# A change to a kernel

A Trainium2 kernel in raw Bass. Each change is traced through the code before it is run; then its result is given, and at the end why.

## The inputs

From the reference program:

~~~python
D_MODEL = 1024
BATCH = 1
SEQ = 512
DEPTH = 2
GRID_W = 64
HEAD_DIM = 64
QBLK = 128
EPS = 1e-6
NEG_INF = -1e30
ROPE_THETA = 10000.0
A_HEADS = 4
A_WIN_R = 8
A_WIN_C = 16
A_COL_BLK = 16
A_KEY_COLS = 32
B_HEADS = 4
B_KV_HEADS = 2
B_WINDOW = 128
T5_BUCKETS = 32
T5_MAX_DIST = 128
C_HEADS = 4
C_KV_HEADS = 2
D_HEADS = 4
D_Q_LORA = 256
D_KV_LORA = 128
D_NOPE = 64
D_ROPE = 32
D_V = 64
N_BRANCH = 4
BRANCH_W = 256
D_FF = ((8 * D_MODEL + 3 * 256 - 1) // (3 * 256)) * 256
A_W = A_HEADS * HEAD_DIM
B_QW = B_HEADS * HEAD_DIM
B_KVW = B_KV_HEADS * HEAD_DIM
C_QW = C_HEADS * HEAD_DIM
C_KVW = C_KV_HEADS * HEAD_DIM
IN_SPLITS = (A_W, A_W, A_W, B_QW, B_KVW, B_KVW, C_QW, C_KVW, C_KVW,
             D_Q_LORA, D_KV_LORA, D_ROPE, N_BRANCH * D_MODEL)
IN_WIDTH = sum(IN_SPLITS)
kernel_name = 'hybrid_gated_encoder_block'
_drawn_inputs = setup_inputs
def setup_inputs(seed: int = 0) -> dict:
    key = jax.random.key(seed)
    ks = jax.random.split(key, 20)
    f32 = jnp.float32
    def nrm(k, shape, scale):
        return jax.random.normal(k, shape, f32) * scale
    def gain(k, shape):
        return 1.0 + 0.05 * jax.random.normal(k, shape, f32)
    return {
        'x': nrm(ks[0], (BATCH, SEQ, D_MODEL), 1.0),
        'w_in': nrm(ks[1], (DEPTH, D_MODEL, IN_WIDTH), D_MODEL ** -0.5),
        'a_rpb': nrm(ks[2], (DEPTH, A_HEADS, 2 * A_WIN_R - 1, 2 * A_WIN_C - 1), 0.5),
        'b_sink': nrm(ks[3], (DEPTH, B_HEADS), 1.0),
        't5_bias': nrm(ks[4], (T5_BUCKETS, B_HEADS), 0.5),
        'c_q_norm': gain(ks[5], (DEPTH, HEAD_DIM)),
        'c_k_norm': gain(ks[6], (DEPTH, HEAD_DIM)),
        'd_q_norm': gain(ks[7], (DEPTH, D_Q_LORA)),
        'd_kv_norm': gain(ks[8], (DEPTH, D_KV_LORA)),
        'd_w_q_up': nrm(ks[9], (DEPTH, D_Q_LORA, D_HEADS * (D_NOPE + D_ROPE)), D_Q_LORA ** -0.5),
        'd_w_kv_up': nrm(ks[10], (DEPTH, D_KV_LORA, D_HEADS * (D_NOPE + D_V)), D_KV_LORA ** -0.5),
        'w_branch': nrm(ks[11], (DEPTH, N_BRANCH, BRANCH_W, D_MODEL), BRANCH_W ** -0.5),
        'w_out': nrm(ks[12], (DEPTH, D_MODEL, D_MODEL), D_MODEL ** -0.5),
        'ln_pre_mix': gain(ks[13], (DEPTH, D_MODEL)),
        'ln_post_mix': gain(ks[14], (DEPTH, D_MODEL)),
        'ln_pre_ffn': gain(ks[15], (DEPTH, D_MODEL)),
        'ln_post_ffn': gain(ks[16], (DEPTH, D_MODEL)),
        'ffn_w_gu': nrm(ks[17], (DEPTH, D_MODEL, 2 * D_FF), D_MODEL ** -0.5),
        'ffn_w_down': nrm(ks[18], (DEPTH, D_FF, D_MODEL), D_FF ** -0.5),
    }
def setup_inputs(seed=0):
    import zlib
    import numpy as np
    out = dict(_drawn_inputs(seed))
    spreads = {}
    factors = {'b_sink': 8.0, 'c_q_norm': 3.47, 'c_k_norm': 3.959, 'd_q_norm': 2.903}
    for name, (base, spread) in spreads.items():
        noise = np.random.default_rng([zlib.crc32(name.encode()), seed]).standard_normal(out[name].shape)
        drawn = base * np.exp(spread * noise) if base else spread * noise
        out[name] = __import__('jax').numpy.asarray(drawn.astype(out[name].dtype))
    for name, factor in factors.items():
        out[name] = (out[name] * factor).astype(out[name].dtype)
    return out
~~~

## The kernel

This version passes the check below. Parts that the changes do not touch are left out, as marked.

~~~python
from contextlib import ExitStack
import numpy as np
import concourse.bass as bass
from concourse import mybir
ALU = mybir.AluOpType
ACT = mybir.ActivationFunctionType
AX = mybir.AxisListType
F32 = mybir.dt.float32
F32R = mybir.dt.float32r
I32 = mybir.dt.int32
P = 128
DM = 1024
KD = DM // P
S = 512
NT = S // P
L = 2
HD = 64
GRID_W, ROWS = 64, 8
# ... lines 19 to 22 left out
QL, KVL, ROPE, DQK = 256, 128, 32, 96
ROPE_THETA = 10000.0
BR = "DABC"
W_IN_AT = dict(Aq=0, Ak=256, Av=512, Bq=768, Bkv=1024, Cq=1280, Ckv=1536, Dlat=1792, gates=2208)
N_LAT = W_IN_AT["gates"] - W_IN_AT["Dlat"]
# ... lines 28 to 43 left out
Y0 = {b: 16 * i + 8 for i, b in enumerate(BR)}
# ... lines 45 to 47 left out
N_MAIN = DOWNM0 + KD
WORK = []
for _b in BR:
    WORK += dict(D=["Dlat0", "Dlat1", "Dlat2"] + [f"Dq{t}" for t in range(NT)] + [f"Dkv{t}" for t in range(NT)],
                 A=["Aq0", "Aq1", "Ak0", "Ak1", "Av0", "Av1"], B=["Bq0", "Bq1", "Bk", "Bv"],
                 C=["Cq0", "Cq1", "Ck", "Cv"])[_b]
    WORK += [("score", _b, h, t) for h in range(4) for t in range(NT)]
WORK_AT = {n: i for i, n in enumerate(WORK)}
N_WORK = len(WORK)
TURN = [("stat", "pre_mix"), ("spread", "pre_mix")]
for _b in BR:
    TURN += dict(D=[("latent", c) for c in range(3)] + [(x, h) for h in range(4) for x in ("Dq", "Dk")],
                 B=["Bv0", "Bv1"], C=[("C", c) for c in range(3)]).get(_b, [])
    TURN += [("prob", _b, h, k) for h in range(4) for k in range(NT)]
for _n in ("post_mix", "pre_ffn", "post_ffn"):
# ... lines 63 to 70 stand in the diff
    SPLIT += dict(D=[("latent", c) for c in range(3)] + [("V", "D", t) for t in range(NT)]
                  + [(x, h) for h in range(4) for x in ("Dq", "Dk")],
                  A=["Aq0", "Aq1", "Ak0", "Ak1"] + [("V", "A", t) for t in range(NT)],
                  B=["Bq0", "Bq1", "Bk"] + [("V", "B", t) for t in range(NT)],
                  C=[("V", "C", t) for t in range(NT)] + [("C", c) for c in range(3)])[_b]
# ... lines 76 to 83 left out
COPY = [f"Dlat{t}" for t in range(NT)] + [f"Dq{t}" for t in range(NT)] + [f"Dk{t}" for t in range(NT)] + ["Cq0", "Cq1", "Ck"]
COPY_AT = {n: i for i, n in enumerate(COPY)}
# ... lines 86 to 102 stand in the diff
def banded(b):
    return b in "AB"
# ... lines 105 to 119 left out
BIAS_X = 512
# ... lines 121 to 124 left out
def at(l, per_layer, n):
    return l * per_layer + n
def view(ap, dims):
    return bass.AP(tensor=ap.tensor, offset=ap.offset, ap=[list(ap.ap[0])] + [list(d) for d in dims])
def program(nc, stream, x_in, const_in, params_in, rpb_in, t5_in, hot_in, out):
# ... lines 130 to 133 left out
    base = (nc.sbuf_base + 31) // 32 * 32
# ... lines 135 to 138 left out
    K = 1024
    x = sb("x", [P, KD, S], F32, 0)
    h_hi = sb("h_hi", [P, KD, S], F32R, 16 * K)
    h_lo = sb("h_lo", [P, KD, S], F32R, 32 * K)
# ... lines 143 to 145 left out
    Z = 96 * K
    gates = sb("gates", [P, KD, S], F32, Z)
    merged = sb("merged", [P, KD, S], F32, Z + 16 * K)
# ... lines 149 to 153 left out
    yt = sb("yt", [P, 2, S], F32, Z + 52 * K)
    QT, KT = Z + 56 * K, Z + 72 * K
# ... lines 156 to 161 left out
    d_tm = sb("d_tm", [P, NT, 416], F32, QT)
    d_sq = sb("d_sq", [P, NT, 384], F32, QT + 6656)
# ... lines 164 to 175 left out
    t5_row = sb("t5_row", [4, BIAS_X], F32, QT + 4 * K)
    V = Z + 88 * K
# ... lines 178 to 187 left out
    r_all = sb("r_all", [P, S], F32, at_params + (4 * N_PARAM + 31) // 32 * 32 + 320)
    def scratch(name, offset):
# ... lines 190 to 196 stand in the diff
        return const[:, CONST[name][0]:CONST[name][1]]
    def param(name, j=0, n=1):
# ... lines 199 to 202 left out
    r_in, r_out, r_tmp = tiny[:, 0:24], tiny[:, 24:48], tiny[:, 48:72]
    r_token = tiny[:, 72:76]
# ... lines 205 to 208 left out
    with ExitStack() as ctx:
        def psum(name):
            return ctx.enter_context(nc.psum_tensor(name, [P, 512], F32))
        def sem(name):
            return ctx.enter_context(nc.semaphore(name))
        main = [psum(f"main{i}") for i in range(2)]
        work = [psum(f"work{i}") for i in range(3)]
        turn = [psum(f"turn{i}") for i in range(2)]
        pv = psum("pv")
# ... lines 218 to 224 left out
        main_done = sem("main_done")
# ... lines 226 to 228 left out
        pv_done = sem("pv_done")
        hi_done = sem("hi_done")
        lo_done = sem("lo_done")
        copied = sem("copied")
# ... lines 233 to 236 left out
        tanh_done = sem("tanh_done")
        y_used = sem("y_used")
        merged_done = sem("merged_done")
        squared = sem("squared")
        kept_done = sem("kept_done")
# ... lines 242 to 248 stand in the diff
        gate_scaled = sem("gate_scaled")
        summed = sem("summed")
        factor_done = sem("factor_done")
        scaled = sem("scaled")
        x_dve = sem("x_dve")
        x_pool = sem("x_pool")
# ... lines 255 to 264 left out
        t5_mm = sem("t5_mm")
        t5_copied = sem("t5_copied")
        t5_ready = sem("t5_ready")
        rpb_sem = sem("rpb_sem")
        rpb_in_place = sem("rpb_in_place")
# ... lines 270 to 276 left out
        def _(sp):
            sp.dma_start(hot[:, :], hot_in).then_inc(t5_loaded, 16)
            sp.dma_start(t5[:, :], t5_in).then_inc(t5_loaded, 16)
            def load(l, n, slot, size):
                sp.wait_ge(piece_split, l * NP_ + n + 1)
                src = stream[bass.ds(l * NP_ + n, 1), :, 0:size].rearrange("a p c -> (a p) c")
                sp.dma_start(raw[:, slot, 0:size], src).then_inc(piece_in[slot], 16)
            sp.dma_start(const[:, :], const_in).then_inc(loaded, 16)
            with sp.Fori(0, L) as l:
# ... lines 286 to 289 left out
                        load(l, 2 * i + s, s, 2048)
                with sp.Fori(DOWN0 // 2, NP_ // 2) as i:
# ... lines 292 to 303 stand in the diff
                pool.sem_inc(waited, 1)
                pool.tensor_scalar(w_hi[:, slot, 0:size], raw[:, slot, 0:size], 1.0, 0.0, ALU.mult, ALU.add).then_inc(piece_hi, 1)
# ... lines 306 to 312 left out
            def free_after(l, n):
# ... lines 314 to 320 left out
                if name.startswith("out"):
                    return main_done, at(l, N_MAIN, WOUT0 + 2 * int(name[3:]) + 2 + 1)
                if name.startswith("gate"):
                    return main_done, at(l, N_MAIN, GATE0[name[4]] + 2 * int(name[5]) + 2 + 1)
# ... lines 325 to 339 stand in the diff
                    for s in range(2):
                        split(l, (2 * i + s, i), s, 2048, (main_done, at(l, N_MAIN, (2 * i + s - OUT0) * 2 + WOUT0 - 2 + 1)))
                for n in (DOWN0, DOWN0 + 1):
                    split(l, n, n % 2, KH * P, (main_done, at(l, N_MAIN, (n - OUT0) * 2 + WOUT0 - 2 + 1)))
# ... lines 344 to 349 stand in the diff
            pe.wait_ge(t5_loaded, 32)
            pe.matmul(work[0][0:4, :], t5[:, :], hot[:, :], start=True, stop=True).then_inc(t5_mm, 1)
            pe.wait_ge(t5_copied, 1)
# ... lines 353 to 359 left out
            def wait_split(l, name):
                pe.wait_ge(lo_done, at(l, N_SPLIT, SPLIT_AT[name] + 1))
# ... lines 362 to 390 left out
            def wait_turn(l, t):
# ... lines 392 to 403 left out
                elif n in ("Bv0", "Bv1"):
                    wait_split(l, ("V", "B", 2 * int(n[2]) + 1))
                else:
                    wait_split(l, n)
            def mean_square(l, name):
                sc, t = scratch_of[name], TURN_AT[("stat", name)]
                wait_turn(l, t)
                def tile(sq, first, last):
                    for tt in range(NT):
                        mm = pe.matmul(turn[t % 2][:, tt:tt + 1], sq[:, P * tt:P * tt + P], mean,
# ... lines 414 to 426 stand in the diff
            def spread(l, name):
                t = TURN_AT[("spread", name)]
                wait_turn(l, t)
                pe.wait_ge(factor_done, at(l, 4, NORMS.index(name) + 1))
# ... lines 431 to 433 left out
            def gate_steps(l, b, point):
                before = GATE_POINTS[b][point - 1] if point else 0
                for s in range(before, GATE_POINTS[b][point]):
                    j, k, which = s // STEPS, s % STEPS // 3, s % 3
                    m = GATE0[b] + j
                    if s % STEPS == 0:
                        wait_main(l, m)
                        if j % 2 == 0:
                            wait_piece(l, PIECE[f"gate{b}{j // 2}"])
                    slot = PIECE[f"gate{b}{j // 2}"] % 2
                    col = 256 * k + P * (j % 2)
                    w = (w_lo if which == 2 else w_hi)[:, slot, col:col + P]
                    mm = pe.matmul(main[m % 2][:, :], w, (h_lo if which == 1 else h_hi)[:, k, :],
                                   start=(s % STEPS == 0), stop=(s % STEPS == STEPS - 1))
                    if s % STEPS == STEPS - 1:
                        mm.then_inc(main_done, 1)
# ... lines 450 to 483 left out
            def head(l, b, h):
                (q_h, q_l), (k_h, k_l) = queries(b, h), keys(b, h)
                for t in range(NT):
                    w = WORK_AT[("score", b, h, t)]
                    ks = window(b, t)
# ... lines 489 to 493 left out
                def turn_prob(k):
# ... lines 495 to 497 left out
                    pe.wait_ge(prob_done, at(l, 64, 16 * BR.index(b) + 4 * h + qs[-1] + 1))
                    for q in qs:
                        a = P * (k - window(b, q)[0])
# ... lines 501 to 506 stand in the diff
                    v = slice(HD * (h % 2), HD * (h % 2) + P)
# ... lines 508 to 510 left out
                    if h % 2 == 1 and k == NT - 1:
                        mm.then_inc(pv_done, 1)
# ... lines 513 to 522 left out
                turn_prob(3)
# ... lines 524 to 529 stand in the diff
                for d in range(KD):
                    m = Y0[b] + d
# ... lines 532 to 538 left out
                    mm.then_inc(main_done, 1)
            with pe.Fori(0, L) as l:
# ... lines 541 to 556 left out
                gate_steps(l, "D", 0)
                spread(l, "pre_mix")
                gate_steps(l, "D", 1)
# ... lines 560 to 562 left out
                gate_steps(l, "D", 2)
# ... lines 564 to 580 left out
                gate_steps(l, "D", 3)
# ... lines 582 to 586 left out
                        gate_steps(l, "D", 4 + 2 * h + i)
# ... lines 588 to 596 left out
                for j in range(2):
# ... lines 598 to 604 stand in the diff
                for j in range(2):
# ... lines 606 to 609 left out
                pe.wait_ge(feature_done, at(l, len(FEATURE), FEATURE.index("Bv") + 1))
                for j in range(2):
# ... lines 612 to 618 stand in the diff
                by_token(l, "Cq0", PIECE["Cq"], (0, 1), 0, 256, 256)
# ... lines 620 to 623 left out
                gate_steps(l, "C", 0)
# ... lines 625 to 630 stand in the diff
                    head(l, "C", h)
                branch_out(l, "C")
                with pe.Fori(0, 2) as i:
                    for s in range(2):
                        pe.wait_ge(piece_split, l * NP_ + 2 * i + (OUT0 + s + 3))
                        for j in range(2):
                            m = 2 * s + j
                            if m < 2:
                                pe.wait_ge(y_used, at(l, 4 * KD, 3 * KD + 6 + m + 1))
                            pe.wait_ge(kept_done, l * 2 * KD + 4 * i + m + 1)
                            for k in range(KD):
                                if m == 0:
                                    wait_split(l, ("merged", k))
                                a = 256 * k + P * j
                                mm = three(main[m % 2][:, :], w_hi[:, s, a:a + P], w_lo[:, s, a:a + P],
                                           h_hi[:, k, :], h_lo[:, k, :], k == 0, k == KD - 1)
# ... lines 647 to 656 stand in the diff
                            a = 256 * k + P * j
                            mm = three(ffn_bank[s][j][:, :], w_hi[:, s, a:a + P], w_lo[:, s, a:a + P],
                                       h_hi[:, k, :], h_lo[:, k, :], k == 0, k == KD - 1)
# ... lines 660 to 671 stand in the diff
                        gate_up(i, s, (0,))
                        gate_up(i, s, (1,))
# ... lines 674 to 689 left out
        def _(act):
# ... lines 691 to 696 left out
            def wait_work_done(l, name):
                act.wait_ge(work_done, at(l, N_WORK, WORK_AT[name] + 1))
            copies = iter(COPY)
            def copy(l, name, dst, src):
                assert next(copies) == name
                act.activation(dst, src, ACT.Copy).then_inc(copied, 1)
            def keep(l, name):
                i, sc, kept = NORMS.index(name), scratch_of[name], kept_of[name]
                m0 = WOUT0 if name == "post_mix" else DOWNM0
# ... lines 706 to 727 stand in the diff
                for j in gate_tiles(b, point):
                    act.wait_ge(gate_scaled, at(l, 4 * KD, KD * BR.index(b) + j + 1))
                    act.activation(gates[:, j, :], gates[:, j, :], ACT.Tanh, scale=0.5).then_inc(tanh_done, 1)
            def value_parts(l, b, t, src, scale=1.0):
                hi(l, ("V", b, t), value_place(v_hi, b, t), src, scale)
            def head(l, b, h):
# ... lines 734 to 750 left out
                if h % 2:
                    act.wait_ge(pv_done, at(l, 9, 1 + 2 * BR.index(b) + h // 2 + 1))
                    dst, src = o_hi[:, h // 2, :], pv[:, :]
# ... lines 754 to 759 stand in the diff
            act.wait_ge(t5_copied, 1)
            act.dma_start(t5_first, t5_row[:, :]).then_inc(t5_sem, 16)
            act.wait_ge(loaded, 16)
            with act.Fori(0, L) as l:
# ... lines 764 to 768 left out
                mixer_input(l)
# ... lines 770 to 785 stand in the diff
                gate_tanh(l, "D", 0)
# ... lines 787 to 851 left out
                for j in range(3):
                    wait_turn_done(l, ("C", j))
                    src = turn[TURN_AT[("C", j)] % 2][:, :]
                    if j < 2:
# ... lines 856 to 861 stand in the diff
                    act.wait_ge(merged_done, at(l, 3 * KD, 2 * KD + d + 1))
                    hi(l, ("merged", d), h_hi[:, d, :], merged[:, d, :], 0.5)
                keep(l, "post_mix")
                ffn_input(l)
                with act.Fori(0, KF // 2) as i:
                    for s in range(2):
                        act.wait_ge(ffn_scaled, l * KF + 2 * i + s + 3)
                        act.activation(ffn_t[:, s, :], ffn_g[:, s, :], ACT.Tanh, scale=0.5).then_inc(ffn_tanh, 1)
                        act.wait_ge(ffn_full, l * KF + 2 * i + s + 1)
                        act.sem_inc(waited, 1)
                        act.activation(act_hi[:, bass.ds(2 * i + s, 1), :].rearrange("p a s -> p (a s)"), ffn_g[:, s, :],
                                       ACT.Copy).then_inc(hi_done, 1)
                keep(l, "post_ffn")
        @block.vector
# ... lines 876 to 886 stand in the diff
                ins.then_inc(chain, 1)
# ... lines 888 to 890 left out
            def lo(l, name, dst, src, part, scale=None, after=None):
                assert next(splits) == name
                dve.wait_ge(hi_done, at(l, N_SPLIT, SPLIT_AT[after or name] + 1))
                if scale is None:
                    dve.tensor_tensor(dst, src, part.bitcast(F32), ALU.subtract).then_inc(lo_done, 1)
                else:
                    dve.scalar_tensor_tensor(out=dst, in0=src, scalar=scale, in1=part.bitcast(F32),
                                             op0=ALU.mult, op1=ALU.subtract).then_inc(lo_done, 1)
            def feature_tile(l, name, in_order=False):
                n = FEATURE.index(name)
                dve.wait_ge(work_done, at(l, N_WORK, WORK_AT[name] + 1))
                dst, src, factors = feature[:, n % 4, :], work[WORK_AT[name] % 3][:, :], r_all[:, :]
                if in_order:
                    dst, src, factors = in_sequence(dst), in_blocks(src), in_blocks(factors)
                dve.tensor_tensor(dst, src, factors, ALU.mult).then_inc(feature_done, 1)
            def gate_scale(l, b, point):
                for j in gate_tiles(b, point):
                    if j == 0 and b != BR[0]:
                        dve.wait_ge(y_used, at(l, 4 * KD, KD * BR.index(b)))
                    m = GATE0[b] + j
                    dve.wait_ge(main_done, at(l, N_MAIN, m + 2))
                    dve.tensor_tensor(gates[:, j, :], main[m % 2][:, :], r_all[:, :], ALU.mult).then_inc(gate_scaled, 1)
            def root(l, n, last=None):
                v, y, t = r_in[:, 0:n], r_out[:, 0:n], r_tmp[:, 0:n]
                step(l, dve.tensor_scalar(y.bitcast(I32), v.bitcast(I32), -0.5, float(0x5F3759DF), ALU.mult, ALU.add))
                for i in range(3):
# ... lines 917 to 919 left out
                    if i == 2 and last is not None:
                        e.then_inc(last, 1)
# ... lines 922 to 928 stand in the diff
                    dve.wait_ge(squared, at(l, 4 * KD, KD * i + d + 1))
# ... lines 930 to 936 stand in the diff
                dve.wait_ge(turn_done, at(l, N_TURN, t + 1))
                step(l, dve.tensor_scalar(r_in[:, 0:NT], turn[t % 2][:, 0:NT], EPS, None, ALU.add))
# ... lines 939 to 944 left out
                return turn[TURN_AT[("spread", name)] % 2][:, :]
# ... lines 946 to 951 stand in the diff
            def output_factor(l, name):
# ... lines 953 to 960 stand in the diff
                    dve.tensor_tensor(x[:, d, :], x[:, d, :], kept[:, d, :], ALU.add).then_inc(x_dve, 1)
            def wait_work_done(l, name):
                dve.wait_ge(work_done, at(l, N_WORK, WORK_AT[name] + 1))
            def value_parts(l, b, t, src, scale=None):
                last = dict(A=t | 1, B=t | 1, D=t).get(b, NT - 1)
                lo(l, ("V", b, t), value_place(v_lo, b, t), src, value_place(v_hi, b, t), scale, after=("V", b, last))
            def window_bias(l, h):
                a, blocks = 0, ((1, 2), (0, 3), (0, 2))
                for v, (b0, nb) in enumerate(blocks):
                    src = view(rpb[:, h, 16 * b0:], [[16, nb], [RPB_ROW, ROWS], [1, 16]])
                    mask = view(c("maskA")[:, 48 * v + 16 * b0:], [[16, nb], [0, ROWS], [1, 16]])
                    dst = bias_a[:, h % 2, a:a + nb * P].rearrange("p (b r c) -> p b r c", r=ROWS, c=16)
                    step(l, dve.tensor_tensor(dst, src, mask, ALU.add))
                    a += nb * P
            def head(l, b, h):
# ... lines 976 to 1014 left out
                if h % 2:
                    j = h // 2
                    dst, src, part = o_lo[:, j, :], pv[:, :], o_hi[:, j, :]
# ... lines 1018 to 1049 stand in the diff
                cos, sin = (c(n).rearrange("p (t c) -> p t c", t=NT) for n in ("cosD", "sinD"))
                k1, k2 = d_tm[:, :, 384:400], d_tm[:, :, 400:416]
# ... lines 1052 to 1082 left out
                gate_outputs(l, "D")
                for n, (dst, part, scale) in enumerate(((qa_lo[:, 0, :], qa_hi[:, 0, :], HD ** -0.5), (qa_lo[:, 1, :], qa_hi[:, 1, :], HD ** -0.5),
# ... lines 1085 to 1090 stand in the diff
                    for a in range(2):
                        src = work[WORK_AT[f"Av{t // 2}"] % 3][:, 256 * (t % 2) + P * a:256 * (t % 2) + P * a + P]
                        e = dve.scalar_tensor_tensor(out=value_place(v_lo, "A", t)[:, a], in0=src.rearrange("p (c d) -> p c d", d=HD),
# ... lines 1094 to 1102 stand in the diff
                for n, (dst, part, scale) in enumerate(((qa_lo[:, 0, :], qa_hi[:, 0, :], HD ** -0.5), (qa_lo[:, 1, :], qa_hi[:, 1, :], HD ** -0.5),
                                                        (ka_lo[:, 0, :], ka_hi[:, 0, :], None))):
# ... lines 1105 to 1140 left out
                for j in range(3):
                    src = turn[TURN_AT[("C", j)] % 2][:, :]
                    if j < 2:
# ... lines 1144 to 1156 stand in the diff
                token_factor(l, "pre_ffn")
                step(l, dve.tensor_copy(r_ffn[:, :], factor("pre_ffn")))
                dve.sem_inc(waited, 1)
                with dve.Fori(0, KF // 2) as i:
                    for s in range(2):
                        n = l * KF + 2 * i + s
                        gate_bank, up_bank = ffn_bank[s]
                        dve.wait_ge(main_done, l * N_MAIN + 4 * i + (GUM0 + 2 * s + 2))
# ... lines 1165 to 1167 left out
                        dve.scalar_tensor_tensor(out=ffn_g[:, s, :], in0=ffn_t[:, s, :], scalar=1.0, in1=ffn_g[:, s, :],
                                                 op0=ALU.add, op1=ALU.mult).then_inc(ffn_gate, 1)
                        dve.wait_ge(ffn_gate, n + 1)
                        dve.wait_ge(main_done, l * N_MAIN + 4 * i + (GUM0 + 2 * s + 3))
                        dve.tensor_tensor(ffn_t[:, s, :], up_bank[:, :], r_ffn[:, :], ALU.mult).then_inc(ffn_up, 1)
                        dve.wait_ge(ffn_up, n + 3)
                        dve.scalar_tensor_tensor(out=ffn_g[:, s, :], in0=ffn_g[:, s, :], scalar=0.5, in1=ffn_t[:, s, :],
                                                 op0=ALU.mult, op1=ALU.mult).then_inc(ffn_full, 1)
                        dve.wait_ge(hi_done, l * N_SPLIT + 2 * i + (ACT0 + s + 1))
                        j = bass.ds(2 * i + s, 1)
# ... lines 1178 to 1185 stand in the diff
        k, n = w.shape
        return w.reshape(k // P, P, n).transpose(1, 0, 2).reshape(P, -1)
# ... lines 1188 to 1253 left out
def kernel(x, w_in, a_rpb, b_sink, t5_bias, c_q_norm, c_k_norm, d_q_norm, d_kv_norm, d_w_q_up, d_w_kv_up,
# ... lines 1255 to 1282 left out
    args = [nc.dram_tensor(n, a.shape, F32, kind="ExternalInput").ap() for n, a in arrays.items()]
    args.append(nc.dram_tensor("out", (P, KD, S), F32, kind="ExternalOutput").ap())
# ... lines 1285 to 1289 left out
~~~

## The check

Each version is built for the chip and then run in the instruction-level simulator with its race detector on. The run must end, and the outputs must be finite and agree with the reference within bounds. A version can fail by a data race, a semaphore race, a deadlock, NaN or inf, wrong values, a read of memory that it has not written, or a refusal by the build. The simulator fills memory that was never written with NaN and refuses most reads of bytes that still belong to an earlier tile. The race detector takes semaphore waits and drains, with what follows from them, as order. Queue order serves between TensorE's matmuls and transposes, except in the row-tile case below; on another engine it does not order a compute instruction's write after an earlier compute instruction's read, whatever the distance. It also counts as data races, when nothing orders them, two engines on one PSUM bank and 32-partition quadrant, reads included; two matmuls from different row tiles of one tiling mode into one bank and quadrant; and two Pool instructions in which different Q7 cores both read or both write the same 16 partitions, the cores being counted from each operand's start partition. A wait on an engine's compute instruction covers its earlier compute instructions. Most reads of SBUF or PSUM bytes last written under another tensor's name are refused, padding included.

## Change 1, to the kernel above

~~~diff
--- before.py
+++ after.py
@@ -63,8 +63,9 @@
     TURN += [("stat", _n), ("spread", _n)]
 TURN_AT = {n: i for i, n in enumerate(TURN)}
 N_TURN = len(TURN)
-X_BY_DVE = 3
-N_X = X_BY_DVE + KD
+MIX_DVE, FFN_DVE = 3, 5
+N_X = MIX_DVE + KD
+X0 = KD - FFN_DVE
 NORMS = ["pre_mix", "post_mix", "pre_ffn", "post_ffn"]
 SPLIT = [("h", "pre_mix", d) for d in range(KD)]
 for _b in BR:
@@ -86,17 +87,19 @@
 N_COPY = len(COPY)
 FEATURE = ["Aq0", "Aq1", "Ak0", "Ak1", "Bq0", "Bq1", "Bk", "Bv"]
 STEPS = 3 * KD
-GATE_BEFORE = dict(D=[24, 48, 48, 72, 73, 75, 76, 78, 79, 81, 82, 84], A=[0], B=[0], C=[72])
+GATE_BEFORE = dict(D=[24, 48, 48, 72, 73, 75, 76, 78, 79, 81, 82, 84], A=[0], B=[0], C=[58, 63, 67, 72])
 def gate_points(b):
+    a_b = (9, 9, 9, 9, 3, 3, 3, 3, 0), (8, 8, 8, 8, 3, 3, 2, 2, 6)
+    heads, last = dict(A=a_b, B=a_b, D=((3, 3, 3, 6, 3, 3, 2, 4, 0), (3, 3, 2, 5, 2, 2, 2, 2, 6)),
+                       C=((3, 3, 3, 8, 3, 3, 3, 4, 0), (3, 3, 3, 5, 3, 2, 2, 3, 6)))[b]
     points = list(GATE_BEFORE[b])
-    for _ in range(4):
-        for n in dict(A=(9, 9, 9, 9, 3, 3, 3, 3), B=(9, 9, 9, 9, 3, 3, 3, 3), D=(3, 3, 3, 6, 3, 3, 2, 4), C=(3, 3, 3, 8, 3, 3, 3, 4))[b]:
-            points.append(points[-1] + n)
+    for n in 3 * heads + last:
+        points.append(points[-1] + n)
     assert points[-1] == 8 * STEPS
     return points
 GATE_POINTS = {b: gate_points(b) for b in BR}
 def gate_point(b, h, n):
-    return len(GATE_BEFORE[b]) + 8 * h + n
+    return len(GATE_BEFORE[b]) + 9 * h + n
 def gate_tiles(b, point):
     before = GATE_POINTS[b][point - 1] if point else 0
     return range(before // STEPS, GATE_POINTS[b][point] // STEPS)
@@ -190,7 +193,7 @@
         return dict(sq=sb(f"sq_{name}", [P, 2, S], F32, offset), sum=sb(f"sum_{name}", [P, S], F32, offset + 4 * K))
     norm_z, norm_h = scratch("z", Z + 16 * K), scratch("h", 32 * K)
     norm_f = dict(sq=sb("sq_f", [P, KD, S], F32, Z + 40 * K), sum=sb("sum_f", [P, S], F32, Z + 56 * K))
-    scratch_of = dict(pre_mix=norm_z, post_mix=norm_z, pre_ffn=norm_f, post_ffn=norm_h)
+    scratch_of = dict(pre_mix=norm_f, post_mix=norm_z, pre_ffn=norm_f, post_ffn=norm_h)
     kept_h = sb("kept_h", [P, KD, S], F32, 16 * K)
     kept_of = dict(post_mix=gates, post_ffn=kept_h)
     def c(name):
@@ -242,7 +245,7 @@
         recip_done = sem("recip_done")
         params_in_place = sem("params_in_place")
         lat_half = sem("lat_half")
-        sq_added = sem("sq_added")
+        lat_squared = sem("lat_squared")
         token_ready = sem("token_ready")
         mix_factor = sem("mix_factor")
         feature_done = sem("feature_done")
@@ -292,12 +295,15 @@
                     for s in range(2):
                         load(l, 2 * i + s, s, KH * P)
             for d in range(0, KD, 2):
-                sp.wait_ge(x_dve, L * N_X + d + 2)
+                sp.wait_ge(x_dve, at(L, N_X, X0 + min(d + 2, FFN_DVE)))
+                if d + 2 > FFN_DVE:
+                    sp.wait_ge(x_pool, at(L, KD, d + 2 - FFN_DVE))
                 sp.dma_start(out[:, d:d + 2, :], x[:, d:d + 2, :]).then_inc(stored, 16)
             sp.wait_ge(stored, 16 * KD // 2)
         @block.gpsimd
         def _(pool):
             pool.sem_inc(piece_split, 2)
+            pool.sem_inc(x_pool, X0)
             def split(l, n, slot, size, freed):
                 pool.wait_ge(piece_in[slot], l * (8 * NP_) + (n // 2 if isinstance(n, int) else n[1]) * 16 + 16)
                 pool.wait_ge(*freed)
@@ -325,15 +331,9 @@
                 return main_done, at(l, N_MAIN, Y0[name[6]] + KD + 1)
             with pool.Fori(0, L) as l:
                 split(l, 0, 0, PIECES[0][1], (main_done, at(l, N_MAIN, 1)))
-                sq, total = norm_z["sq"], norm_z["sum"][:, :]
-                for d in range(1, KD):
-                    if d > 1:
-                        pool.wait_ge(sq_added, at(l, KD - 1, d - 1))
-                    pool.wait_ge(squared, at(l, 4 * KD, d + 1))
-                    pool.tensor_tensor(total, sq[:, 0, :] if d == 1 else total, sq[:, d % 2, :], ALU.add).then_inc(sq_added, 1)
                 for n in range(1, GU0 + 2):
                     split(l, n, n % 2, PIECES[n][1], free_after(l, n - 2) if n >= 2 else (main_done, at(l, N_MAIN, 1)))
-                for d in range(X_BY_DVE, KD):
+                for d in range(MIX_DVE, KD):
                     pool.wait_ge(scaled, at(l, 2 * KD, d + 1))
                     pool.tensor_tensor(x[:, d, :], x[:, d, :], gates[:, d, :], ALU.add).then_inc(x_pool, 1)
                 with pool.Fori(GU0 // 2 + 1, DOWN0 // 2) as i:
@@ -344,6 +344,9 @@
                 with pool.Fori(DOWN0 // 2 + 1, NP_ // 2) as i:
                     split(l, (2 * i, i), 0, KH * P, (down_half, l * KD + i - DOWN0 // 2))
                     split(l, (2 * i + 1, i), 1, KH * P, (main_done, at(l, N_MAIN, DOWNM0 + i - DOWN0 // 2 + 1)))
+                for i, d in enumerate(range(FFN_DVE, KD)):
+                    pool.wait_ge(scaled, at(l, 2 * KD, KD + i + 1))
+                    pool.tensor_tensor(x[:, d, :], x[:, d, :], kept_h[:, d, :], ALU.add).then_inc(x_pool, 1)
         @block.tensor
         def _(pe):
             pe.sem_inc(main_done, 1)
@@ -414,13 +417,13 @@
                                        start=first and tt == 0, stop=last, skip_group_check=True)
                     return mm
                 if name == "pre_mix":
-                    pe.wait_ge(sq_added, at(l, KD - 1, KD - 1))
+                    pe.wait_ge(summed, at(l, 4 * KD - 2, KD))
                     tile(sc["sum"][:, :], True, True).then_inc(turn_done, 1)
                 elif name == "pre_ffn":
-                    pe.wait_ge(summed, at(l, 3 * KD - 2, 2 * KD - 1))
+                    pe.wait_ge(summed, at(l, 4 * KD - 2, 3 * KD - 1))
                     tile(sc["sum"][:, :], True, True).then_inc(turn_done, 1)
                 else:
-                    pe.wait_ge(summed, at(l, 3 * KD - 2, KD - 1 if name == "post_mix" else 3 * KD - 2))
+                    pe.wait_ge(summed, at(l, 4 * KD - 2, 2 * KD - 1 if name == "post_mix" else 4 * KD - 2))
                     tile(sc["sum"][:, :], True, False)
                     pe.wait_ge(squared, at(l, 4 * KD, KD * (NORMS.index(name) + 1)))
                     tile(sc["sq"][:, 1, :], False, True).then_inc(turn_done, 1)
@@ -501,6 +504,8 @@
                         mm = pe.transpose(turn[t % 2][:, P * q:P * q + P], prob[:, q, a:a + P], ident)
                     mm.then_inc(turn_done, 1)
                 def values(k):
+                    if h == 0 and k == 0:
+                        wait_split(l, ("V", b, NT - 1))
                     qs = [q for q in range(NT) if k in window(b, q)]
                     a, z = P * qs[0], P * (qs[-1] + 1)
                     wait_split(l, ("prob", b, h, k))
@@ -524,6 +529,7 @@
                 gate_steps(l, b, gate_point(b, h, 7))
                 values(2)
                 values(3)
+                gate_steps(l, b, gate_point(b, h, 8))
             def branch_out(l, b):
                 n = PIECE[f"branch{b}"]
                 wait_piece(l, n)
@@ -598,7 +604,7 @@
                     by_token(l, f"Av{j}", PIECE["Av"], (2 * j, 2 * j + 1), 0, 256, 256)
                 for h in range(4):
                     if h == 0:
-                        wait_split(l, ("V", "A", NT - 1))
+                        wait_split(l, "Ak1")
                     head(l, "A", h)
                 branch_out(l, "A")
                 wait_piece(l, PIECE["Bq"])
@@ -612,7 +618,7 @@
                     turn_tiles(l, f"Bv{j}", [feature[:, 3, P * t:P * t + P] for t in (2 * j, 2 * j + 1)])
                 for h in range(4):
                     if h == 0:
-                        wait_split(l, ("V", "B", NT - 1))
+                        wait_split(l, "Bk")
                     head(l, "B", h)
                 branch_out(l, "B")
                 wait_piece(l, PIECE["Cq"])
@@ -625,6 +631,7 @@
                 for j in range(3):
                     pe.wait_ge(c_ready, at(l, 1, 1))
                     turn_tiles(l, ("C", j), [c_tm[:, t, P * j:P * j + P] for t in range(NT)])
+                    gate_steps(l, "C", 1 + j)
                 for h in range(4):
                     if h == 0:
                         wait_split(l, ("C", 2))
@@ -647,10 +654,10 @@
                             mm.then_inc(main_done, 1)
                 mean_square(l, "post_mix")
                 spread(l, "post_mix")
-                def gate_up(i, s, js, first=False):
-                    for j in js:
+                def gate_up(i, s, js, ks=range(KD), first=False):
+                    for j in js if ks[0] == 0 else ():
                         pe.wait_ge(ffn_up if j else ffn_scaled, l * KF + 2 * i + s + 1)
-                    for k in range(KD):
+                    for k in ks:
                         if first:
                             wait_split(l, ("h", "pre_ffn", k))
                         for j in js:
@@ -660,12 +667,14 @@
                             if k == KD - 1:
                                 mm.then_inc(main_done, 1)
                 wait_piece(l, GU0)
-                gate_up(0, 0, (0, 1), True)
+                gate_up(0, 0, (0, 1), first=True)
                 wait_piece(l, GU0 + 1)
-                gate_up(0, 1, (0,))
+                gate_up(0, 1, (0,), range(2))
                 mean_square(l, "pre_ffn")
-                gate_up(0, 1, (1,))
+                gate_up(0, 1, (0,), range(2, KD))
+                gate_up(0, 1, (1,), range(1))
                 spread(l, "pre_ffn")
+                gate_up(0, 1, (1,), range(1, KD))
                 with pe.Fori(1, KF // 2) as i:
                     for s in range(2):
                         pe.wait_ge(piece_split, l * NP_ + 2 * i + (GU0 + s + 3))
@@ -706,22 +715,22 @@
                 for d in range(KD):
                     act.wait_ge(main_done, at(l, N_MAIN, m0 + d + 2))
                     if d >= 2:
-                        act.wait_ge(summed, at(l, 3 * KD - 2, (0 if name == "post_mix" else 2 * KD - 1) + d - 1))
+                        act.wait_ge(summed, at(l, 4 * KD - 2, (KD if name == "post_mix" else 3 * KD - 1) + d - 1))
                     act.activation(sc["sq"][:, d % 2, :], main[d % 2][:, :], ACT.Square).then_inc(squared, 1)
                     act.activation(kept[:, d, :], main[d % 2][:, :], ACT.Copy, scale=param(name, d)).then_inc(kept_done, 1)
             def mixer_input(l):
                 for d in range(KD):
-                    act.wait_ge(x_dve, at(l, N_X, d + 1))
+                    act.wait_ge(x_dve, at(l, N_X, X0 + d + 1 if d < FFN_DVE else N_X))
+                    if d >= FFN_DVE:
+                        act.wait_ge(x_pool, at(l, KD, d - FFN_DVE + 1))
                     hi(l, ("h", "pre_mix", d), h_hi[:, d, :], x[:, d, :], param("pre_mix", d))
-                    if d >= 2:
-                        act.wait_ge(sq_added, at(l, KD - 1, max(1, d - 2)))
-                    act.activation(norm_z["sq"][:, d % 2, :], x[:, d, :], ACT.Square).then_inc(squared, 1)
+                    act.activation(norm_f["sq"][:, d, :], x[:, d, :], ACT.Square).then_inc(squared, 1)
             def ffn_input(l):
                 for d in range(KD):
-                    if d < X_BY_DVE:
-                        act.wait_ge(x_dve, at(l, N_X, KD + d + 1))
+                    if d < MIX_DVE:
+                        act.wait_ge(x_dve, at(l, N_X, N_X + d + 1))
                     else:
-                        act.wait_ge(x_pool, at(l, KD - X_BY_DVE, d - X_BY_DVE + 1))
+                        act.wait_ge(x_pool, at(l, KD, X0 + d - MIX_DVE + 1))
                     hi(l, ("h", "pre_ffn", d), h_hi[:, d, :], x[:, d, :], param("pre_ffn", d))
                     act.activation(norm_f["sq"][:, d, :], x[:, d, :], ACT.Square).then_inc(squared, 1)
             def gate_tanh(l, b, point):
@@ -754,6 +763,7 @@
                     if b == "B":
                         dst, src = in_blocks(dst), in_sequence(src)
                     hi(l, ("o", b, h // 2), dst, src)
+                gate_tanh(l, b, gate_point(b, h, 8))
             act.sem_inc(kept_done, 2)
             for d in range(0, KD, 2):
                 act.dma_start(x[:, d:d + 2, :], x_in[:, d:d + 2, :]).then_inc(x_loaded[d // 2], 16)
@@ -770,16 +780,16 @@
                 act.wait_ge(t5_sem, 16 * l + 16)
                 act.dma_start(t5_line, bass.AP(tensor=t5_first.tensor, offset=0, ap=[[0, P], [1, 4 * BIAS_X]])).then_inc(t5_sem, 16)
                 act.wait_ge(token_ready, at(l, 1, 1))
-                for t in range(NT):
-                    if t < 3:
-                        wait_work_done(l, f"Dlat{t}")
-                    else:
-                        act.wait_ge(pv_done, at(l, 9, 1))
-                    bank, r = (work[t] if t < 3 else pv), r_token[:, t:t + 1]
-                    act.activation(d_sq[:, t, 0:QL], bank[:, 0:QL], ACT.Square, scale=r, accum_out=r_in[:, t:t + 1])
-                    act.activation(d_sq[:, t, QL:384], bank[:, QL:384], ACT.Square, scale=r, accum_out=r_in[:, NT + t:NT + t + 1])
+                act.wait_ge(pv_done, at(l, 9, 1))
+                banks = work + [pv]
+                for t in range(NT):
+                    r = r_token[:, t:t + 1]
+                    act.activation(d_sq[:, t, 0:QL], banks[t][:, 0:QL], ACT.Square, scale=r, accum_out=r_in[:, t:t + 1])
+                    e = act.activation(d_sq[:, t, QL:384], banks[t][:, QL:384], ACT.Square, scale=r, accum_out=r_in[:, NT + t:NT + t + 1])
+                e.then_inc(lat_squared, 1)
+                for t in range(NT):
                     assert next(copies) == f"Dlat{t}"
-                    act.activation(d_tm[:, t, :], bank[:, 0:N_LAT], ACT.Copy, scale=r).then_inc(copied, 1)
+                    act.activation(d_tm[:, t, :], banks[t][:, 0:N_LAT], ACT.Copy, scale=r_token[:, t:t + 1]).then_inc(copied, 1)
                 act.wait_ge(t5_sem, 16 * l + 32)
                 act.dma_start(bias_b[:, :, :], bass.AP(tensor=t5_line.tensor, offset=P - 1,
                                                        ap=[[4 * BIAS_X - 1, P], [BIAS_X, 4], [1, 384]])).then_inc(t5_ready, 16)
@@ -856,6 +866,8 @@
                         hi(l, ("C", j), qa_hi[:, j, :], src, HD ** -0.5)
                     else:
                         hi(l, ("C", j), ka_hi[:, 0, :], src)
+                for j in range(3):
+                    gate_tanh(l, "C", 1 + j)
                 for h in range(4):
                     head(l, "C", h)
                 for d in range(KD):
@@ -876,11 +888,12 @@
         def _(dve):
             dve.sem_inc(ffn_scaled, 2)
             dve.sem_inc(ffn_up, 2)
+            dve.wait_ge(t5_mm, 1)
+            dve.tensor_copy(t5_row[:, :], work[0][0:4, :]).then_inc(t5_copied, 1)
+            dve.sem_inc(x_dve, X0)
             for d in range(KD):
                 dve.wait_ge(x_loaded[d // 2], 16)
                 dve.sem_inc(x_dve, 1)
-            dve.wait_ge(t5_mm, 1)
-            dve.tensor_copy(t5_row[:, :], work[0][0:4, :]).then_inc(t5_copied, 1)
             dve.wait_ge(loaded, 16)
             steps = [0]
             def step(l, ins):
@@ -922,7 +935,7 @@
                     else:
                         step(l, e)
             def sum_squares(l, name, tiles):
-                base = dict(post_mix=0, pre_ffn=KD - 1, post_ffn=2 * KD - 1)[name]
+                base = dict(pre_mix=0, post_mix=KD, pre_ffn=2 * KD - 1, post_ffn=3 * KD - 1)[name]
                 i, sc = NORMS.index(name), scratch_of[name]
                 ring = sc["sq"].shape[1]
                 for d in range(tiles):
@@ -930,7 +943,7 @@
                     if d == 0:
                         dve.tensor_copy(sc["sum"][:, :], sc["sq"][:, 0, :]).then_inc(summed, 1)
                     else:
-                        dve.wait_ge(summed, at(l, 3 * KD - 2, base + d))
+                        dve.wait_ge(summed, at(l, 4 * KD - 2, base + d))
                         dve.tensor_tensor(sc["sum"][:, :], sc["sum"][:, :], sc["sq"][:, d % ring, :], ALU.add).then_inc(summed, 1)
             def token_factor(l, name, keep=None):
                 t = TURN_AT[("stat", name)]
@@ -946,6 +959,7 @@
             def mixer_input(l):
                 for d in range(KD):
                     lo(l, ("h", "pre_mix", d), h_lo[:, d, :], x[:, d, :], h_hi[:, d, :], param("pre_mix", d))
+                sum_squares(l, "pre_mix", KD)
                 token_factor(l, "pre_mix", r_token)
                 dve.tensor_copy(r_all[:, :], factor("pre_mix")).then_inc(mix_factor, 1)
                 dve.wait_ge(mix_factor, at(l, 1, 1))
@@ -953,8 +967,8 @@
                 sum_squares(l, name, KD - 1)
                 dve.wait_ge(kept_done, at(l, 2 * KD, KD * (name == "post_ffn") + KD + 2))
                 token_factor(l, name)
-            def add_output(l, name, d, add):
-                n, kept = KD * (name == "post_ffn") + d + 1, kept_of[name]
+            def add_output(l, name, d, i, add):
+                n, kept = KD * (name == "post_ffn") + i + 1, kept_of[name]
                 dve.tensor_tensor(kept[:, d, :], kept[:, d, :], factor(name), ALU.mult).then_inc(scaled, 1)
                 if add:
                     dve.wait_ge(scaled, at(l, 2 * KD, n))
@@ -1018,32 +1032,37 @@
                     if b == "B":
                         dst, src, part = in_blocks(dst), in_sequence(src), in_blocks(part)
                     lo(l, ("o", b, j), dst, src, part)
+                gate_scale(l, b, gate_point(b, h, 8))
             def gate_outputs(l, b):
-                for d in range(KD + (b == BR[-1])):
-                    if d < KD:
-                        m = Y0[b] + d
-                        dve.wait_ge(main_done, at(l, N_MAIN, m + 2))
-                        dve.wait_ge(tanh_done, at(l, 4 * KD, KD * BR.index(b) + d + 1))
-                        dst = merged[:, d, :] if b == BR[0] else yt[:, d % 2, :]
-                        if b != BR[0] and d >= 2:
-                            dve.wait_ge(merged_done, at(l, 3 * KD, KD * (BR.index(b) - 1) + d - 1))
-                        dve.scalar_tensor_tensor(out=dst, in0=gates[:, d, :], scalar=1.0, in1=main[m % 2][:, :],
-                                                 op0=ALU.add, op1=ALU.mult).then_inc(y_used, 1)
-                        if b != BR[0]:
-                            dve.wait_ge(y_used, at(l, 4 * KD, KD * BR.index(b) + d + 1))
-                            dve.tensor_tensor(merged[:, d, :], merged[:, d, :], yt[:, d % 2, :], ALU.add).then_inc(merged_done, 1)
-                    if b == BR[-1] and d:
-                        lo(l, ("merged", d - 1), h_lo[:, d - 1, :], merged[:, d - 1, :], h_hi[:, d - 1, :], 0.5)
+                def merged_lo(d):
+                    lo(l, ("merged", d), h_lo[:, d, :], merged[:, d, :], h_hi[:, d, :], 0.5)
+                for d in range(KD):
+                    m = Y0[b] + d
+                    dve.wait_ge(main_done, at(l, N_MAIN, m + 2))
+                    dve.wait_ge(tanh_done, at(l, 4 * KD, KD * BR.index(b) + d + 1))
+                    dst = merged[:, d, :] if b == BR[0] else yt[:, d % 2, :]
+                    if b != BR[0] and d >= 2:
+                        dve.wait_ge(merged_done, at(l, 3 * KD, KD * (BR.index(b) - 1) + d - 1))
+                    dve.scalar_tensor_tensor(out=dst, in0=gates[:, d, :], scalar=1.0, in1=main[m % 2][:, :],
+                                             op0=ALU.add, op1=ALU.mult).then_inc(y_used, 1)
+                    if b != BR[0]:
+                        dve.wait_ge(y_used, at(l, 4 * KD, KD * BR.index(b) + d + 1))
+                        dve.tensor_tensor(merged[:, d, :], merged[:, d, :], yt[:, d % 2, :], ALU.add).then_inc(merged_done, 1)
+                    if b == BR[-1] and d >= KD - 2:
+                        merged_lo(d - (KD - 2))
+                for d in range(2, KD) if b == BR[-1] else ():
+                    merged_lo(d)
             with dve.Fori(0, L) as l:
                 dve.wait_ge(params_in_place, 16 * l + 16)
+                mixer_input(l)
                 for part in (v_hi, v_lo):
                     dve.memset(part[:, :, :, HD:2 * HD].rearrange("p a b c -> p (a b) c").bitcast(F32), 0.0).then_inc(v_clear, 1)
-                mixer_input(l)
                 gate_scale(l, "D", 0)
-                dve.wait_ge(copied, at(l, N_COPY, COPY_AT["Dlat3"] + 1))
+                dve.wait_ge(lat_squared, at(l, 1, 1))
                 dve.tensor_scalar(r_in[:, 0:NT], r_in[:, 0:NT], 1.0 / QL, EPS, ALU.mult, ALU.add)
                 step(l, dve.tensor_scalar(r_in[:, NT:2 * NT], r_in[:, NT:2 * NT], 1.0 / KVL, EPS, ALU.mult, ALU.add))
                 root(l, 2 * NT)
+                dve.wait_ge(copied, at(l, N_COPY, COPY_AT["Dlat3"] + 1))
                 for i, (lo_c, hi_c) in enumerate(((0, QL), (QL, QL + KVL))):
                     dve.tensor_tensor(d_tm[:, :, lo_c:hi_c], d_tm[:, :, lo_c:hi_c],
                                       view(r_out[:, NT * i:], [[1, NT], [0, hi_c - lo_c]]), ALU.mult).then_inc(latents, 1)
@@ -1085,6 +1104,8 @@
                                                         (ka_lo[:, 0, :], ka_hi[:, 0, :], None), (ka_lo[:, 1, :], ka_hi[:, 1, :], None))):
                     feature_tile(l, FEATURE[n])
                     lo(l, FEATURE[n], dst, feature[:, n, :], part, scale)
+                dve.wait_ge(rpb_in_place, 128 * l + 128)
+                window_bias(l, 0)
                 for t in range(NT):
                     assert next(splits) == ("V", "A", t)
                     dve.wait_ge(hi_done, at(l, N_SPLIT, SPLIT_AT[("V", "A", t | 1)] + 1))
@@ -1094,9 +1115,9 @@
                                                      scalar=r_token[:, t:t + 1], in1=value_place(v_hi, "A", t)[:, a].bitcast(F32),
                                                      op0=ALU.mult, op1=ALU.subtract)
                     e.then_inc(lo_done, 1)
-                dve.wait_ge(rpb_in_place, 128 * l + 128)
-                for h in range(4):
-                    window_bias(l, h)
+                for h in range(4):
+                    if h:
+                        window_bias(l, h)
                     head(l, "A", h)
                 gate_outputs(l, "A")
                 dve.wait_ge(t5_ready, 16 * l + 16)
@@ -1144,13 +1165,15 @@
                         lo(l, ("C", j), qa_lo[:, j, :], src, qa_hi[:, j, :], HD ** -0.5)
                     else:
                         lo(l, ("C", j), ka_lo[:, 0, :], src, ka_hi[:, 0, :])
+                for j in range(3):
+                    gate_scale(l, "C", 1 + j)
                 for h in range(4):
                     head(l, "C", h)
                 gate_outputs(l, "C")
                 output_factor(l, "post_mix")
                 for d in range(KD + 2):
                     if d < KD:
-                        add_output(l, "post_mix", d, d < X_BY_DVE)
+                        add_output(l, "post_mix", d, d, d < MIX_DVE)
                     if d >= 2:
                         lo(l, ("h", "pre_ffn", d - 2), h_lo[:, d - 2, :], x[:, d - 2, :], h_hi[:, d - 2, :], param("pre_ffn", d - 2))
                 sum_squares(l, "pre_ffn", KD)
@@ -1178,8 +1201,10 @@
                         dve.tensor_tensor(act_lo[:, j, :].rearrange("p a s -> p (a s)"), ffn_g[:, s, :],
                                           act_hi[:, j, :].rearrange("p a s -> p (a s)").bitcast(F32), ALU.subtract).then_inc(lo_done, 1)
                 output_factor(l, "post_ffn")
-                for d in range(KD):
-                    add_output(l, "post_ffn", d, True)
+                for i, d in enumerate([*range(FFN_DVE, KD), *range(FFN_DVE)]):
+                    add_output(l, "post_ffn", d, i, d < FFN_DVE)
+                dve.wait_ge(x_dve, at(l, N_X, N_X + MIX_DVE + FFN_DVE))
+                dve.sem_inc(x_dve, X0)
                 dve.sem_inc(chain, N_CHAIN - steps[0])
 def weight_stream(w_in, w_q, w_kv, w_branch, w_out, w_gu, w_down):
     def piece(w):
~~~

### Trace

1. The diff, hunk by hunk.
 - Constants: `MIX_DVE, FFN_DVE = 3, 5`, so `N_X = 11` and `X0 = 3`.
 - Gates: C gets four leading points, and every head gets a ninth.
 - `scratch_of["pre_mix"]` becomes `norm_f`.
 - `sq_added` is replaced by `lat_squared`.
 - SP's final waits now use `x_dve` and `x_pool`.
 - Pool: an initial `x_pool` increment is added, the square sums are removed, and post-FFN adds for d=5..7 are added.
 - PE: `summed` targets change, the V wait moves into `values`, gate point 8 and three C points are added, and the first FFN gate/up group is cut up.
 - ACT: waits are renumbered, and latent squares now come before the copies.
 - DVE: the t5 copy comes first, `sum_squares` covers pre_mix, the v memset comes later, `merged` splits are delayed, and A's first bias moves up. Post-FFN order becomes 5,6,7,0..4, with a closing `x_dve` increment.

2. `x_dve` count. The start gives 3, then eight loads, making 11. Each layer adds 3 (mix) + 5 (ffn) + 3 = 11.
 - Layer 0 mixer, d=0, waits 4, which is the first load. d=4 waits 8, and d≥5 waits 11.
 - Layer 1, d=0, waits 15, which is 11+3+1. d=4 waits 19, and d≥5 waits 22.
 - `ffn_input` waits 12, 13, 14 in layer 0, and 23 up in layer 1.
 - SP waits 27, 29, 30, 30, and the last engine add gives 30.
 Can the bare `sem_inc` overtake the adds? `dve.wait_ge(x_dve, at(l, N_X, N_X + MIX_DVE + FFN_DVE))` waits 19 in layer 0, exactly the count after the fifth add, so it cannot.

3. `x_pool` count. The start is 3, and each layer adds 5+3=8=KD.
 - Layer 0: mixer d=5..7 waits 1..3, which the start meets, and `x_dve` 11 covers the loads. `ffn_input` d=3..7 waits 4..8.
 - Layer 1: the mixer waits 9..11, met by the post-FFN adds. `ffn_input` waits 12..16.
 - SP waits 17 and 19, and Pool ends at 19.

4. Post-FFN adds. `scaled` in layer 0 counts 8+i+1 with d=5,6,7 first, and Pool waits 9, 10, 11 for those tiles. `kept_h` lies on `h_hi`. Can ACT overwrite `kept_h[:, 5, :]` before Pool reads it? ACT's `h_hi[:, 5, :]` write follows `x_pool` 9, signalled by the Pool add that reads that tile. Tiles 0..4 have the same cover from `x_dve`. DVE reads Pool's x tiles only after `hi_done`, whose ACT instruction waited on `x_pool`.
 Tiles 3 and 4 change hands between Pool and DVE. The pre_ffn splits order Pool's mix add before DVE's FFN add, and `scaled` orders the reverse case.

5. `summed` has 8+7+8+7 = 30 increments, equal to `4 * KD - 2`. The bases are 0, 8, 15, 23. PE waits 8, 15, 23, 30. ACT's two-slot ring in `keep` waits 8+d-1 or 23+d-1, the sum that consumed tile d-2. The pre_mix ring has eight slots, so ACT needs no reuse wait within the stage.

6. The scratch move. `sq_f` occupies Z+40K..Z+56K, and `sum_f` occupies Z+56K..Z+58K, the first 2K of QT.
 - `t5_row` starts at QT+4K, clear of `sum_f`.
 - `d_tm` starts at QT. Could ACT overwrite `sum_f` while PE reads it? ACT waits `token_ready`, which comes after `token_factor` waited `turn_done`, so the PE read is finished.
 - In layer 1, old FFN contents there are read by the down matmuls. ACT's first square waits on `x_dve` 15, after `output_factor` waited for the kept tiles.
 - `yt` overlaps `sq_f` tiles 6 and 7 but is written only in branch A or later.
 The placement of `rpb` and the issue point of its DMA are left out. Nothing printed puts them in this range.

7. Latents. `pv_done` covers the earlier PE instructions, so the three work banks are complete too. The last square increments `lat_squared`, covering the earlier accumulator writes, and DVE then edits `r_in`. DVE touches `d_tm` only after `copied` for Dlat3. Dlat0..3 occupy four distinct banks, so delaying the copies alone does not block Dlat3.

8. Gate arithmetic.
 - D: 84 + 3·27 + 27 = 192.
 - A and B: 3·48 + 48 = 192.
 - C: 72 + 3·30 + 30 = 192.
 There are nine points per head, and `gate_point` uses 9. Head 3 of A goes 144, 152, 160, 168, 176, 179, 182, 184, 186, 192. Tile 6 completes at n=2 and tile 7 at n=8. D's and C's tile 7 also completes at n=8. Could DVE wait there for work PE issues only after a later DVE result? PE's point 8 follows `values(3)`, whose prob splits precede DVE's point 8, so there is no cycle.
 C's points 58, 63, 67, 72 complete tile 2 at point 3. DVE reaches that wait after all three C splits, which are what PE's turn banks need.

9. The later V wait. Scores for A need q and k, covered by "Ak1". The first `values(0)` waits for V. Score banks 1 and 2 reuse Av0's and Av1's banks, so `wait_work` has to name their release. That body is left out. The analogous `wait_turn` names it by the previous occupant: `elif n in ("Bv0", "Bv1")`. This stays an open risk. In B, score 2 reuses Bv's bank, and `feature_done` for Bv is awaited explicitly.
 `window_bias(l, 0)` now precedes V's splits. Its step count is unchanged, so `N_CHAIN` still fits.

10. `merged_lo` runs in order 0, 1, then 2..7, matching `SPLIT`. ACT's hi waits on `merged_done`, ordering the DVE write before the DVE read.
 FFN: `range(2)` then `range(2, KD)` keeps start at k=0 and stop at k=7. The up half starts after the gate half has finished, so the `main_done` order holds. The mean-square and spread matmuls between them use turn banks. The older order had live FFN data across spread too, including both banks of slot 1. The conditional wait runs once per bank.

11. Forecast. Every renumbered semaphore adds up in the first, second and final use. The riskiest new access is `norm_f` at layer start, with its sum under `d_tm`. `token_ready` closes that overlap, and `x_dve` closes the layer turn. The left-out `wait_work` body and `rpb` placement leave some chance of a race. A pass is expected.

Verdict before the run: it passes the check (chance of passing: 77 in 100).

### Result

The version passed the check.

## Why change 1 passed

A near version failed with a semaphore race:

~~~text
SemaphoreRace: Activation (I-4873) waits for semaphore $138 x_dve >= 19, which can be met by DVE (I-8596) (incremented it to 19) and also by DVE (I-8597) (incremented it to 22): on hardware the wait may pass after either.
~~~

From that version to this one:

~~~diff
--- before.py
+++ after.py
@@ -1204,4 +1204,5 @@
                 for i, d in enumerate([*range(FFN_DVE, KD), *range(FFN_DVE)]):
                     add_output(l, "post_ffn", d, i, d < FFN_DVE)
+                dve.wait_ge(x_dve, at(l, N_X, N_X + MIX_DVE + FFN_DVE))
                 dve.sem_inc(x_dve, X0)
                 dve.sem_inc(chain, N_CHAIN - steps[0])
~~~

`x_dve` is raised both by add instructions and by a bare `dve.sem_inc(x_dve, X0)` closing each layer. In layer 0 it starts at 3, reaches 11 with the loads, 14 with the three mix adds and 19 with the five FFN adds; the bare increment makes it 22. In layer 1 ACT's `mixer_input` waits 15 to 19 for tiles 0 to 4. The wait for 19 guards `x[:, 4, :]`, the last tile DVE adds.

The near version lacks `dve.wait_ge(x_dve, at(l, N_X, N_X + MIX_DVE + FFN_DVE))`. Its message says that `x_dve >= 19` can be met by I-8596 (to 19) and by I-8597 (to 22). Those are likely the fifth FFN add and the bare increment. If the increment fires first, 18 becomes 21 and ACT may read tile 4 before its add has landed. In the passing version DVE waits for 19 before it increments, so only the add can supply 19.

The rule comes from the message. The Trainium skill's PSUM page gives the chip-side ground: a semaphore increment done by the sequencer waits only for earlier instructions to be dispatched, not completed. The near version on a chip: not run.

The trace in hindsight. The forecast was right. Step 2 decided it: it asked whether the bare `sem_inc` could overtake the adds and closed that with the wait for 19 in layer 0, the very line the near version lacks. The recount agrees: `N_X` 11, SP waits 27, 29, 30, 30, `x_pool` ending at 19, 30 `summed` increments, and gate totals of 192. Step 9 rested on the left-out `wait_work` body, and step 6 on the left-out `rpb` placement. The pass settles both doubts for the simulator only.

To carry over. Where a change pads a semaphore with a bare increment after counted compute instructions, check that the issuing engine first passes a wait that covers the last of them (here the wait for the exact count it reaches) or an explicit drain, or that the increment is ordered after the consumer's wait, since a consumer's wait for that count can otherwise be met by the padding.
